# A change to a kernel

A Trainium2 kernel in raw Bass. Each change is traced through the code before it is run; then its result is given, and at the end why.

## The inputs

From the reference program:

~~~python
D_MODEL = 1024
BATCH = 1
SEQ = 256
DEPTH = 1
N_META = 16
POOL_WIDTH = D_MODEL // 2
POOL_WINDOWS = (2, 4, 8, 16)
POOL_GROUP = POOL_WIDTH // len(POOL_WINDOWS)
N_HEADS = 8
HEAD_DIM = 64
ATTN_WIDTH = N_HEADS * HEAD_DIM
Q_BLOCK = 128
RMS_EPS = 1e-6
IN_SIZES = (POOL_WIDTH, POOL_WIDTH, ATTN_WIDTH, ATTN_WIDTH, ATTN_WIDTH, ATTN_WIDTH, N_HEADS, D_MODEL, D_MODEL)
N_IN = 2 * POOL_WIDTH + 4 * ATTN_WIDTH + N_HEADS + 2 * D_MODEL
DEPTH_2 = 2
CHUNK = 64
EPS = 1e-6
N_A_LAYERS = DEPTH_2 // 2
N_B_LAYERS = DEPTH_2 - N_A_LAYERS
A_HEADS = 6
A_HEAD_DIM = 128
A_WIDTH = A_HEADS * A_HEAD_DIM
CONV_K = 4
B_HEADS = 6
QK_NOPE = 128
QK_ROPE = 64
V_HEAD = 128
Q_LORA = 256
KV_LORA = 256
B_WIDTH = B_HEADS * V_HEAD
ROPE_THETA = 10000.0
N_MEM = 256
MEM_HEADS = 4
MEM_HEAD_DIM = 64
MEM_WIDTH = MEM_HEADS * MEM_HEAD_DIM
D_FF = 2816
MIX_WIDTH = A_WIDTH + MEM_WIDTH
A_IN = 4 * A_WIDTH + 2 * A_HEADS + MEM_WIDTH
B_IN = Q_LORA + MEM_WIDTH
_drawn_inputs = setup_inputs
def setup_inputs(seed=0):
    out = dict(first_inputs(seed))
    for name, value in second_inputs(seed + 1).items():
        if name != "x":
            out[name + "_2"] = value
    return out
def setup_inputs(seed=0):
    import zlib
    import numpy as np
    out = dict(_drawn_inputs(seed))
    spreads = {}
    factors = {'norm_g': 4.756,
     'ffn1_norm_2': 4.481,
     'mix_norm_2': 3.507,
     'ffn2_norm_2': 5.605,
     'mem_norm_2': 8.0,
     'a_out_norm_2': 5.469,
     'b_q_norm_2': 8.0,
     'kv_in_norm_2': 8.0,
     'kv_lat_norm_2': 8.0,
     'final_norm_2': 2.814}
    for name, (base, spread) in spreads.items():
        noise = np.random.default_rng([zlib.crc32(name.encode()), seed]).standard_normal(out[name].shape)
        drawn = base * np.exp(spread * noise) if base else spread * noise
        out[name] = __import__('jax').numpy.asarray(drawn.astype(out[name].dtype))
    for name, factor in factors.items():
        out[name] = (out[name] * factor).astype(out[name].dtype)
    return out
~~~

## The kernel

This version passes the check below. Parts that the changes do not touch are left out, as marked.

~~~python
from contextlib import ExitStack
import numpy as np
import concourse.bass as bass
from concourse import mybir
F32 = mybir.dt.float32
F32R = mybir.dt.float32r
I32 = mybir.dt.int32
ALU = mybir.AluOpType
ACT = mybir.ActivationFunctionType
AX = mybir.AxisListType
P = 128
D = 1024
KC = D // P
SEQ = 256
# ... lines 15 to 19 left out
DH, DK = 6, 128
MEMH = 4
# ... lines 22 to 99 left out
STORES = (slice(0, 4), slice(4, 6), slice(6, 8))
FORGET, MEM_A, MEM_B, MLA, HEADS = 0, 8, 12, 16, 22
# ... lines 102 to 105 left out
SCALE = {"forget": HD1 ** -0.5, "mem_a": 64 ** -0.5, "mem_b": 64 ** -0.5, "mla": (128 + 64) ** -0.5}
def kind(a):
    return "forget" if a < MEM_A else "mem_a" if a < MEM_B else "mem_b" if a < MLA else "mla"
# ... lines 109 to 112 left out
def program(nc, dram, out):
    with ExitStack() as ctx:
        def place(name, at, shape, dtype=F32):
            return (nc.alloc_sbuf_tensor_at(name, list(shape), dtype, offset=at),
                    (at + int(np.prod(shape[1:])) * 4 + 31) // 32 * 32)
        x, at = place("x", (nc.sbuf_base + 31) // 32 * 32, [P, KC, SEQ])
        xg, at = place("xg", at, [P, 2, KC, TOK], F32R)
        xg_hi, xg_lo = xg[:, 0], xg[:, 1]
        at_raw = at
        raw, at = place("raw", at, [P, RAW, 2, UNIT])
        w_hi, at = place("w_hi", at, [P, RING, UNIT], F32R)
        w_lo, at = place("w_lo", at, [P, RING, UNIT], F32R)
        acc, at = place("acc", at, [P, TOK])
        sq, at = place("sq", at, [P, 2, TOK])
        root, at = place("root", at, [P, TOK])
        rstd, at = place("rstd", at, [P, TOK])
        rstd_mem, at = place("rstd_mem", at, [P, SEQ])
        par, at = place("par", at, [P, N_PARAM])
        const, at = place("const", at, [P, N_CONST])
        mem_k, at = place("mem_k", at, [P, 2, 2, SEQ])
        mem_v, at = place("mem_v", at, [P, 2, 2, SEQ])
        scaled, _ = place("scaled", at - 4 * 4 * 2 * SEQ, [P, KC, SEQ])
        cos, at = place("cos", at, [P, SEQ])
        sin, at = place("sin", at, [P, SEQ])
        small, at = place("small", at, [P, 96])
        free0 = at
        h_both, at = place("h_both", free0, [P, 2, FT, SEQ], F32R)
        h_hi, h_lo = h_both[:, 0], h_both[:, 1]
        mix_end = at
        spread_r, _ = place("spread_r", at, [P, 2, P])
        gate_n, at = place("gate_n", at, [P, 2, SEQ])
        gate_s, at = place("gate_s", at, [P, 2, SEQ])
        hid, at_kv = place("hid", at, [P, 2, SEQ])
        xk_hi, at = place("xk_hi", at_kv, [P, KC, SEQ], F32R)
        xk_lo, at = place("xk_lo", at, [P, KC, SEQ], F32R)
        assert at <= nc.sbuf_usable_end
        c_kv, at = place("c_kv", free0 + 10 * 4 * SEQ, [P, 2, SEQ])
        c_hi, at = place("c_hi", at, [P, 2, SEQ], F32R)
        c_lo, at = place("c_lo", at, [P, 2, SEQ], F32R)
        rot_k, at = place("rot_k", at, [P, 2, SEQ])
# ... lines 153 to 158 stand in the diff
        v1, at = place("v1", at, [P, 2, 4, 192])
        v_meta, at = place("v_meta", at, [P, 512])
        v_turn, at = place("v_turn", at, [P, 64])
        s_meta, at = place("s_meta", at, [P, 2, P])
        pt1, at = place("pt1", at, [P, 640])
        z_attn, at_z = place("z_attn", at, [P, 4, SEQ])
        turns4, _ = place("turns4", at, [P, 4, SEQ])
        z_pool, at_u = place("z_pool", at_z, [P, 4, SEQ])
        u1, at = place("u1", at_u, [P, 4, TOK])
        pooled, at_g = place("pooled", at, [P, 4, SEQ])
        gates, at_m = place("gates", at_g, [P, KC, 2, SEQ])
        mem_x, at_y = place("mem_x", at_m, [P, KC, SEQ])
        y1, at = place("y1", at_y, [P, 4, SEQ])
        assert at <= nc.sbuf_usable_end
        x0, at = place("x0", at_g, [P, KC, TOK])
        wf = par[:, 0:184]
        wf_hi, at = place("wf_hi", at, [P, 184], F32R)
        wf_lo, at = place("wf_lo", at, [P, 184], F32R)
        assert at <= at_m
        s1, at = place("s1", at_g, [P, 8, N_MASK1])
        pool_tmp, at = place("pool_tmp", at, [P, 2, TOK])
        assert at <= at_m
        sq_in, _ = place("sq_in", at_m, [P, KC, TOK])
        cb, at = place("cb", at_m, [P, 8, TOK])
        bias, at = place("bias", at, [P, 2, N_MASK1])
        assert at <= nc.sbuf_usable_end
        lf, at = place("lf", at_z, [8, SEQ + META])
        lf2, at = place("lf2", at, [8, SEQ + META])
        c8, at = place("c8", at, [8, TOK])
        assert at <= at_u
        pos, at = place("pos", at_u, [P, SEQ], I32)
        ang, at = place("ang", at, [P, SEQ])
        turn, at = place("turn", at, [P, SEQ])
        assert at <= at_u + 4 * 4 * TOK
        pool_hi, at = place("pool_hi", free0, [P, 4, SEQ], F32R)
        pool_lo, at = place("pool_lo", at, [P, 4, SEQ], F32R)
        assert at <= at_k1
        y_hi, at = place("y_hi", at_u, [P, 8, SEQ], F32R)
        assert at <= at_g
        y_lo, at = place("y_lo", at_k1, [P, 8, SEQ], F32R)
        mem_hi, at = place("mem_hi", at_g, [P, KC, SEQ], F32R)
        mem_lo, at = place("mem_lo", at, [P, KC, SEQ], F32R)
        gated, at = place("gated", at_z, [P, 2, 512])
        merged, at = place("merged", at_y, [P, 2, SEQ])
        kqv, at = place("kqv", free0, [P, 18, SEQ])
        gate_a, at = place("gate_a", at, [P, DH, SEQ])
        qm_a, at_w = place("qm_a", at, [P, 2, SEQ])
        cx, at = place("cx", at_w, [P, 2, SEQ + 4])
        cy, at = place("cy", at, [P, 2, SEQ])
        csq, at_b = place("csq", at, [P, 4, SEQ])
        inv_x, at = place("inv_x", at_w, [P, GROUPS, 3, P])
        inv_c, at = place("inv_c", at, [P, GROUPS, 3, P])
        rhs1, at_l = place("rhs1", at_w, [P, DH, P])
        vn1, at_l = place("vn1", at_l, [P, DH, P])
        assert max(at, at_l) <= at_b
        ba, at_c = place("ba", at_b, [38, SEQ])
        cols, at_s = place("cols", at_c, [P, 256])
        sp1, at = place("sp1", at_s, [38, SEQ])
        sp2, at = place("sp2", at, [38, SEQ])
        om_a, _ = place("om_a", at_s, [P, 2, SEQ])
        spread, at_d = place("spread", at, [P, DH, SEQ])
        p_a, at_p = place("p_a", at, [P, 2, 512])
        pt_a, at_p = place("pt_a", at_p, [P, 512])
        assert at_p <= at_d
        dec, at = place("dec", at_d, [P, DH, SEQ])
        at_n = at + DH * SEQ * 4
        inv_f, at = place("inv_f", at_d, [P, GROUPS, 3, P])
        inv_d, at = place("inv_d", at, [P, GROUPS, 3, P])
        d_t, at = place("d_t", at, [P, DH, 2, P])
        assert at <= at_n
        o_t, _ = place("o_t", at_d, [P, 2, DH, P])
        n_lo, at_a = place("n_lo", at_n, [P, DH, 2, P])
        state, at = place("state", at_n, [P, DH, P])
        vn0, at = place("vn0", at, [P, DH, P])
        a_t, at = place("a_t", at_a, [P, 2 * DH, P])
        assert at <= nc.sbuf_usable_end
        wba, at = place("wba", at_a, [P, 394])
        wba_hi, at = place("wba_hi", at, [P, 394], F32R)
        wba_lo, at = place("wba_lo", at, [P, 394], F32R)
        assert at <= nc.sbuf_usable_end
# ... lines 239 to 244 stand in the diff
        lat_hi, at = place("lat_hi", at, [P, 2, SEQ], F32R)
        lat_lo, at = place("lat_lo", at, [P, 2, SEQ], F32R)
        rot_s, at_s = place("rot_s", at, [P, 3, SEQ])
        qsq, _ = place("qsq", at, [P, 2, SEQ])
        cat_lo_b, at = place("cat_lo_b", at_s, [P, 8, SEQ], F32R)
        s_b, at = place("s_b", at, [P, 2, 512])
        pt_b, at = place("pt_b", at, [P, 512])
        qm_b, at = place("qm_b", at, [P, MEMH, SEQ])
        sq_b, _ = place("sq_b", at, [P, KC, SEQ])
        q_nope, at = place("q_nope", at, [P, 6, SEQ])
        q_rope, at = place("q_rope", at, [P, 3, SEQ])
        q_raw, _ = place("q_raw", at, [P, 3, SEQ])
        cat_hi_b, at = place("cat_hi_b", at, [P, 8, SEQ], F32R)
        assert at <= mix_end
        eps_c, one_c, half_c = small[:, 0:1], small[:, 1:2], small[:, 2:3]
        rc1, rcm = small[:, 4:7], small[:, 8:10]
        row_max, neg_max = small[:, 12:16], small[:, 16:20]
        row_sum, row_inv = small[:, 20:24], small[:, 24:28]
        q_var_c, q_scale, q_neg = small[:, 40:42], small[:, 42:44], small[:, 44:46]
        ba_col = cols[:, 0:76].rearrange("p (c r) -> p c r", c=2)
# ... lines 265 to 272 left out
        side = [ctx.enter_context(nc.psum_tensor(f"side{i}", [P, 512], F32)) for i in range(4)]
        def sem(name):
            return ctx.enter_context(nc.semaphore(name))
# ... lines 276 to 285 left out
        qsq_ready, q_summed, q_var, q_scaled, cleared, pair_done, raw_copied = (
            sem(n) for n in ("qsq_ready", "q_summed", "q_var", "q_scaled", "cleared", "pair_done", "raw_copied"))
# ... lines 288 to 296 left out
        probs_ready, pt_ready, pt_copied = sem("probs_ready"), sem("pt_ready"), sem("pt_copied")
        heads_done, o_copied = sem("heads_done"), sem("o_copied")
        q_cleared, v_cleared, c_out, c_in = sem("q_cleared"), sem("v_cleared"), sem("c_out"), sem("c_in")
        bias_ready, meta_done = sem("bias_ready"), sem("meta_done")
        v_out, v_in, v_meta_ready = sem("v_out"), sem("v_in"), sem("v_meta_ready")
        s_meta_ready = sem("s_meta_ready")
        pooled_ready, pool_hi_ready, pool_split = sem("pooled_ready"), sem("pool_hi_ready"), sem("pool_split")
        pool_taken = sem("pool_taken")
        act_z, y_done, y_hi_ready, y_split = sem("act_z"), sem("y_done"), sem("y_hi_ready"), sem("y_split")
        sum_done, merged_hi, merged_split = sem("sum_done"), sem("merged_hi"), sem("merged_split")
        x_new, half_added = sem("x_new"), sem("half_added")
        ang_ready, trig = sem("ang_ready"), sem("trig")
        silu_ready, hid_ready, h_hi_ready, h_ready = (
            sem("silu_ready"), sem("hid_ready"), sem("h_hi_ready"), sem("h_ready"))
        low_half, normed = sem("low_half"), sem("normed")
        conv0, conv_done, csilu, csq_ready, csum = (
            sem("conv0"), sem("conv_done"), sem("csilu"), sem("csq_ready"), sem("csum"))
        gate_silu, tap_done = sem("gate_silu"), sem("tap_done")
        ba_act, ba_dve, ba_t, col_act = (sem(n) for n in ("ba_act", "ba_dve", "ba_t", "col_act"))
        gram, decay_ready, n_ready, a_masked = (
            sem(n) for n in ("gram", "decay_ready", "n_ready", "a_masked"))
# ... lines 318 to 323 stand in the diff
        c_masked, x_ready, x_copied, joined, f_copied, first_ready, turned, second_ready = (
            sem(n) for n in ("c_masked", "x_ready", "x_copied", "joined", "f_copied", "first_ready", "turned",
                             "second_ready"))
        c_first, triangles_in, q_decayed = sem("c_first"), sem("triangles_in"), sem("q_decayed")
        rec_pe, rec_act, rec_dve = sem("rec_pe"), sem("rec_act"), sem("rec_dve")
        o_squared, o_summed, o_early, o_turned, o_gated = (
            sem(n) for n in ("o_squared", "o_summed", "o_early", "o_turned", "o_gated"))
        cat_hi_ready, cat_ready = sem("cat_hi_ready"), sem("cat_ready")
        lat_done, lat_hi_ready, lat_ready = sem("lat_done"), sem("lat_hi_ready"), sem("lat_ready")
        rope_ready = sem("rope_ready")
        scaled_ready, out_ready, stored = sem("scaled_ready"), sem("out_ready"), sem("stored")
        spread_ready, rows_ready = sem("spread_ready"), sem("rows_ready")
        ident = const[:, K_ID:K_ID + P]
        ones = const[:, K_ONE:K_ONE + P]
        rot = const[:, K_ROT:K_ROT + P]
        causal = const[:, K_CAUS:K_CAUS + P]
        def gain(name, m):
            return par[:, GAIN[name] + m:GAIN[name] + m + 1] if isinstance(m, int) else \
                par[:, bass.ds(m + GAIN[name], 1)]
        def piece(tensor, u, b, n=1):
            return tensor[:, u % RING, b * P:(b + n) * P]
        def score_parts(a):
            if kind(a) == "forget":
                return s1[:, a, :], (0, 144), (144, 272)
            if kind(a) == "mla":
                return s_b[:, a % 2, :], (0, 128), (128, 256)
            return (p_a if kind(a) == "mem_a" else s_b)[:, a % 2, :], (0, 256), (256, 256)
        def key_blocks(a):
            if kind(a) == "forget":
                return [(META, P, 0, side[1], 0, 0), (META + P, P, 1, side[1], 256, 256)]
            second = 1 if kind(a) == "mla" else 0
            return [(0, P, 0, side[1], 0, 0), (P, P, second, side[1], 256, 256)]
        def probs_t(a):
            return {"forget": pt1, "mem_a": pt_a}.get(kind(a), pt_b)
        def first_half(which):
            return 2 * FT * FFNS.index(which) - (2 * FFN_FIRST["b1"] if which == "b1" else 0) \
# ... lines 360 to 365 stand in the diff
            return side[g // 2][:, g % 2 * SEQ:(g % 2 + 1) * SEQ]
        def turned_bank(j):
            return (side[0], side[3], side[1])[j]
        def gram_bank(h):
            return (side[3], side[1], side[0])[h % 3]
        def packed(g):
            return main[3 - 3 * g]
        def product(g):
            return side[2 * g]
        def turn_bank(g):
            return side[3 - 2 * g]
        def by_three(bank):
            return bank[:, 0:3 * P].rearrange("p (h n) -> p h n", h=3)
        def heads_of(g):
            return slice(3 * g, 3 * g + 3)
        def triangle(level):
            return triangles[(level - 1) // 3][:, (level - 1) % 3, :].unsqueeze(1).to_broadcast([P, 3, P])
        def level_mask(level):
            mask = const[:, K_LEV + level * P:K_LEV + (level + 1) * P] if level < LEVELS - 1 else triangles[2][:, 1, :]
            return mask.unsqueeze(1).to_broadcast([P, 3, P])
        rec = (main[1], main[2], main[3], main[0])
# ... lines 387 to 395 left out
        def _(sp):
# ... lines 397 to 411 left out
            for j in range(2):
                half = slice(KC // 2 * j, KC // 2 * (j + 1))
# ... lines 414 to 432 left out
        def _(act):
# ... lines 434 to 438 left out
            def split_hi(u, off=0):
# ... lines 440 to 445 left out
                act.activation(w_hi[:, u % RING, 0:n], raw[:, s % RAW, u % 2, 0:n],
                               ACT.Copy).then_inc(hi_ready, 1)
# ... lines 448 to 455 left out
            def scale_hi(dst, src, g):
                act.activation(dst, src, ACT.Copy, scale=g).then_inc(xh_ready, 1)
            def root_of(name, n, width=D):
# ... lines 459 to 461 left out
                act.activation(root[:, 0:n], side[3][:, 0:n], ACT.Sqrt, bias=eps_c,
                               scale=1.0 / width).then_inc(root_ready, 1)
            def exps(a):
# ... lines 465 to 469 left out
                for t, (c, n) in enumerate(parts):
                    i = 2 * (a % 2) + t
                    act.activation(buf[:, c:c + n], src[:, c:c + n], ACT.Exp, bias=neg_max[:, i:i + 1],
                                   scale=q_scale[:, t:t + 1] if kind(a) == "mla" else SCALE[kind(a)], accum_out=row_sum[:, i:i + 1]).then_inc(exp_ready, 1)
            def copy_pt(a):
# ... lines 475 to 478 left out
                act.activation(probs_t(a)[:, 0:n], side[1][:, 0:n], ACT.Copy).then_inc(pt_copied, 1)
# ... lines 480 to 484 left out
            for k in range(KC):
                act.wait_ge(x0_in[k // (KC // 2)], 16)
                scale_hi(xg_hi[:, k, :], x0[:, k, :], gain("in1", k))
                if k == 0:
                    act.activation(wf_hi[:, :], wf, ACT.Copy).then_inc(small_hi, 1)
            act.wait_ge(first_in, 16)
            for i in range(2):
                half = slice(i * KC * P // 2, (i + 1) * KC * P // 2)
                act.activation(w_hi[:, 0, half], raw[:, 0, 0, half], ACT.Copy).then_inc((half_hi, hi_ready)[i], 1)
            for u in range(1, RING + 2):
                if u < 3:
                    rows = slice((u - 1) * KC // 2, u * KC // 2)
# ... lines 497 to 500 left out
            for u in range(40):
# ... lines 502 to 509 left out
                if u == POOL_AT:
                    act.wait_ge(pool_taken, 4)
                    act.activation(y_hi[:, 0:4, :], y1[:, :, :], ACT.Copy).then_inc(y_hi_ready, 1)
# ... lines 513 to 537 left out
                if u == 22:
                    act.wait_ge(pt_ready, 9)
                    act.activation(pt1[:, 384:640], side[1][:, 0:256], ACT.Copy).then_inc(pt_copied, 1)
                    act.wait_ge(scores_ready, 8)
                    act.dma_start(mem_x[:, :, :], dram["mem"]).then_inc(mem_in, 16)
                if u == 23:
                    act.wait_ge(pooled_ready, 4)
                    act.activation(pool_hi[:, :, :], pooled[:, :, :], ACT.Copy).then_inc(pool_hi_ready, 1)
# ... lines 546 to 551 left out
                if u == 27:
                    act.wait_ge(y_done, 1)
                    act.activation(y_hi[:, 4:8, :], y1[:, :, :], ACT.Copy).then_inc(y_hi_ready, 1)
# ... lines 555 to 565 left out
            for m in range(KC):
                act.wait_ge(sum_done, m + 1)
                act.activation(xg_hi[:, m, 0:SEQ], merged[:, m % 2, :], ACT.Copy).then_inc(merged_hi, 1)
# ... lines 569 to 583 left out
            def residual(m, t, c, name, i, per):
# ... lines 585 to 589 left out
                if name == "kv":
                    act.activation(xk_hi[:, row, :], x[:, row, :], ACT.Copy, scale=gain("kv", row))\
                       .then_inc(xk_half, 1)
                square(x[:, row, :], SEQ, c + m)
            def ffn(which):
# ... lines 595 to 602 left out
                def take_low(dst, n, i):
                    act.wait_ge(unit_used, u0 + n + 1 + i * 8)
                    act.activation(dst, main[(t0 + n) % 4][:, SEQ:2 * SEQ], ACT.Copy).then_inc(low_half, 1)
                def up(t, i=0):
# ... lines 607 to 623 left out
                    act.activation(h_hi[:, row, :], hid[:, t % 2, :], ACT.Copy).then_inc(h_hi_ready, 1)
# ... lines 625 to 641 left out
                else:
                    act.activation(root[:, 0:1], one_c, ACT.Sqrt, bias=eps_c)
                    for m in range(KC):
                        slot(u0 + 2 * m)
                        residual(m, FIRST_TILE["down_" + which], SQ0[then], then, 0, 0)
                        act.activation(scaled[:, m, :], x[:, m, :], ACT.Copy, scale=gain("end2", m)).then_inc(scaled_ready, 1)
# ... lines 648 to 657 left out
            act.activation(wba_hi[:, :], wba[:, :], ACT.Copy).then_inc(small_hi, 1)
            for t in range(26):
                if t < 25:
                    slot(u0 + t)
                if t < 18:
# ... lines 663 to 665 left out
                    act.activation(cy[:, t % 2, :], cx[:, t % 2, 3:3 + SEQ], ACT.Copy,
# ... lines 667 to 670 left out
                if 1 <= t <= 12:
                    act.wait_ge(csilu, t)
                    if t > 4:
                        act.wait_ge(csum, t - 4)
# ... lines 675 to 680 left out
                    act.activation(small[32:38, 30:31], par[32:38, C_ALOG:C_ALOG + 1], ACT.Exp).then_inc(ba_act, 1)
                    link(act.activation(sp2[32:38, :], sp2[32:38, :], ACT.Exp, scale=-1.0))
                    act.activation(sp2[32:38, :], sp2[32:38, :], ACT.Ln, bias=one_c[32:38, :]).then_inc(ba_act, 1)
                if t == 7:
                    act.wait_ge(ba_dve, 2)
                    act.dma_start(delta_rows, ba[32:38, :]).then_inc(rows_out, 16)
                if t == 8:
                    act.wait_ge(rows_out, 16)
                    act.dma_start(spread[:, :, :], delta_rows.rearrange("h n -> (h n)").partition_broadcast(P)
                                  .rearrange("p (h n) -> p h n", h=DH)).then_inc(spread_in, 16)
                if 11 <= t < 14:
                    if t == 11:
                        act.wait_ge(spread_in, 16)
                        act.wait_ge(col_copied, 3)
                    for h in (2 * t - 22, 2 * t - 21):
                        for c in range(2):
                            ins = act.activation(dec[:, h, c * P:(c + 1) * P], spread[:, h, c * P:(c + 1) * P],
                                                 ACT.Abs, bias=g_col[:, c, h:h + 1], scale=-1.0)
                    if t == 13:
                        link(ins)
                if t == 13:
# ... lines 702 to 707 stand in the diff
                    act.wait_ge(act_chain, local[0])
                    act.wait_ge(col_act, 1)
                    for i in range(3):
                        ins = act.activation(k_dec[j][:, i, :], side[1 + j][:, i * P:(i + 1) * P], ACT.Copy,
                                             scale=g_last[:, 3 * j + i:3 * j + i + 1])
                    ins.then_inc(kt_done, 1)
                if t == 18:
                    for g in range(GROUPS):
                        act.activation(dec[:, heads_of(g), :], dec[:, heads_of(g), :], ACT.Exp, scale=-1.0)\
                           .then_inc(decay_ready, 1)
                    act.activation(spread[:, :, P:SEQ], spread[:, :, P:SEQ], ACT.Exp).then_inc(late_ready, 1)
                if t in (20, 22, 24):
                    j = (t - 20) // 2
                    act.wait_ge(turned_v, j + 1)
                    act.wait_ge(kv_ready, 1)
                    for i in range(4):
                        h, c = 2 * j + i // 2, i % 2
                        ins = act.activation(kqv[:, 12 + h, c * P:(c + 1) * P], side[2][:, i * P:(i + 1) * P],
                                             ACT.Copy, scale=kv_scale[:, c, h:h + 1])
                    ins.then_inc(vt_done, 1)
            def copy_packed(g, level):
                act.wait_ge(first_ready, 2 * level - 1 + g)
                act.activation(inv_f[:, g, :, :], by_three(packed(g)), ACT.Copy).then_inc(f_copied, 1)
            for level in range(1, LEVELS):
                for g in range(GROUPS):
                    copy_packed(g, level)
                for g in range(GROUPS):
                    act.wait_ge(x_ready, 2 * level - 1 + g)
                    act.activation(inv_x[:, g, :, :], by_three(product(g)), ACT.Copy).then_inc(x_copied, 1)
# ... lines 737 to 739 left out
            def new_values(dst, j, seen):
                act.wait_ge(rec_pe, seen)
                act.activation(dst[:, 3 * j:3 * j + 3, :], rec[j][:, 0:3 * P], ACT.Copy).then_inc(rec_act, 1)
            def square_outputs(c, j):
                heads = slice(3 * j, 3 * j + 3)
# ... lines 745 to 769 left out
            def gate(j):
                pair = slice(2 * j, 2 * j + 2)
                act.activation(gate_a[:, pair, :], gate_a[:, pair, :], ACT.Silu).then_inc(gate_silu, 1)
            gate(0)
            act.wait_ge(o_copied, outputs_before(MEM_B))
            act.activation(cat_hi_a[:, 6:8, :], om_a[:, :, :], ACT.Copy).then_inc(cat_hi_ready, 1)
# ... lines 776 to 778 left out
            for j in range(3):
# ... lines 780 to 782 left out
                act.activation(cat_hi_a[:, 2 * j:2 * j + 2, :], gate_a[:, 2 * j:2 * j + 2, :], ACT.Copy)\
# ... lines 784 to 795 left out
            for t, tile in enumerate((FIRST_TILE["gu_b0"], FIRST_TILE["gu_b0_up"])):
# ... lines 797 to 803 left out
                act.activation(h_hi[:, t, :], hid[:, t, :], ACT.Copy).then_inc(h_hi_ready, 1)
                if t == 0:
                    act.wait_ge(lat_done, 2)
                    act.activation(c_hi[:, :, :], c_kv[:, :, :], ACT.Copy).then_inc(lat_hi_ready, 1)
            for j in range(2):
                slot(first_unit("w_knope") + j)
                if j == 0:
                    act.wait_ge(unit_used, first_unit("w_knope") + 1)
                    for h in range(3):
                        act.activation(k_nope[:, h, :], side[h][:, 0:SEQ], ACT.Copy).then_inc(k_taken, 1)
            for j in range(2):
                slot(first_unit("w_vmla") + j)
            act.activation(v_mla[:, 1, 0:512], side[0][:, :], ACT.Copy).then_inc(v_taken, 1)
            act.activation(v_mla[:, :, 512:768], side[1][:, :].rearrange("p (t n) -> p t n", t=2),
                           ACT.Copy).then_inc(v_taken, 1)
# ... lines 819 to 821 left out
            for j in range(2):
                slot(u0 + j)
                act.wait_ge(evac, FIRST_TILE["in_b"] + j + 1)
                act.activation(lat_hi[:, j, :], lat[:, j, :], ACT.Copy, scale=par[:, C_QLAT + j:C_QLAT + j + 1])\
# ... lines 826 to 829 left out
            def cat_hi(k, done):
                act.wait_ge(heads_done, done)
                act.activation(cat_hi_b[:, k, :], side[2][:, SEQ:2 * SEQ], ACT.Copy).then_inc(cat_hi_ready, 1)
# ... lines 833 to 835 left out
            for i in range(3):
                if i < 2:
                    act.wait_ge(unit_used, r0 + i + 1)
                act.activation(q_raw[:, i, :], main[(FIRST_TILE["qrope"] + i) % 4][:, 0:SEQ], ACT.Copy)\
                   .then_inc(raw_copied, 1)
            exps(MEM_B)
            slot(r0 + 1)
            exps(MEM_B + 1)
            copy_pt(MEM_B)
            slot(r0 + 2)
            exps(MEM_B + 2)
            copy_pt(MEM_B + 1)
            slot(r0 + 3)
            cat_hi(6, MEM_B + 2)
            exps(MEM_B + 3)
            copy_pt(MEM_B + 2)
            act.wait_ge(q_scaled, 1)
            exps(MLA)
            copy_pt(MEM_B + 3)
            exps(MLA + 1)
            cat_hi(7, MEM_B + 4)
# ... lines 857 to 885 left out
            act.activation(spread_r[:, 1, :], ident, ACT.Copy, scale=rstd[:, 1:2]).then_inc(spread_ready, 1)
        @block.vector
        def _(dve):
# ... lines 889 to 924 left out
            def row_maxima(a):
# ... lines 926 to 949 left out
                if kind(a) == "mla":
# ... lines 951 to 978 left out
            for i in range(2):
                half = slice(i * KC * P // 2, (i + 1) * KC * P // 2)
# ... lines 981 to 999 left out
            for u in range(40):
# ... lines 1001 to 1042 left out
                if u < 4:
# ... lines 1044 to 1046 left out
                    for i, rows in enumerate((slice(0, 64), slice(64, P))):
# ... lines 1048 to 1126 left out
            for j in range(KC):
                layer, part = j // 4, j % 4
# ... lines 1129 to 1134 left out
                if part < 2:
                    unit_done(first_unit("w_memkv") + j)
                    taken(mem_k[:, layer, part, :], t0 + j, rstd_mem[:, :]).then_inc(evac, 1)
                elif part == 3:
                    unit_done(first_unit("w_memkv") + j)
                    for i in range(2):
                        dve.tensor_scalar(mem_v[:, layer, i, :], main[(t0 + j - 1 + i) % 4][:, 0:SEQ],
# ... lines 1142 to 1280 left out
            for t in range(25):
# ... lines 1282 to 1292 left out
                else:
                    taken(qm_a[:, t - 18, :] if t < 20 else gate_a[:, t - 20, :], in_tile(t),
# ... lines 1295 to 1322 left out
                if t == 12:
                    dve.wait_ge(csum, 6)
# ... lines 1325 to 1329 left out
                if t == 16:
                    dve.wait_ge(csum, 12)
# ... lines 1332 to 1401 left out
            for j in range(2):
                heads = slice(3 * j, 3 * j + 3)
# ... lines 1404 to 1445 left out
            for t, tile in enumerate((FIRST_TILE["gu_b0"], FIRST_TILE["gu_b0_up"])):
# ... lines 1447 to 1463 left out
                if t == 0:
# ... lines 1465 to 1471 left out
                    for i, half in enumerate((slice(0, 64), slice(64, P))):
# ... lines 1473 to 1495 left out
            for j in range(2):
                unit_done(u0 + 2 + j)
                for i, half in enumerate((slice(0, 64), slice(64, P))):
# ... lines 1499 to 1503 left out
            dve.tensor_scalar(q_var_c, side[2][:, 0:2], 1.0 / (256 * SCALE["mla"] ** 2), EPS / SCALE["mla"] ** 2,
# ... lines 1505 to 1521 left out
            row_maxima(MEM_B)
            rotary(0)
            rotary(1)
            row_maxima(MEM_B + 1)
            normalise(MEM_B)
            split_lo(out0)
            queries(0)
            row_maxima(MEM_B + 2)
            normalise(MEM_B + 1)
# ... lines 1531 to 1536 left out
            normalise(MEM_B + 2)
# ... lines 1538 to 1540 left out
            row_maxima(MEM_B + 3)
            cat_lo(6, 5)
            normalise(MEM_B + 3)
# ... lines 1544 to 1605 left out
        def _(gp):
# ... lines 1607 to 1650 left out
            gp.wait_ge(mask_in, 16)
            gp.wait_ge(c_in, 16)
            for a in range(6):
                add_bias(a)
            gp.wait_ge(v_in, 16)
            gp.tensor_tensor(v_meta[:, :].rearrange("p (h n) -> p h n", h=8),
                             v_turn[:, :].unsqueeze(1).to_broadcast([P, 8, 64]),
                             const[:, K_BLK:K_BLK + 8].unsqueeze(2).to_broadcast([P, 8, 64]),
                             ALU.mult).then_inc(v_meta_ready, 1)
            pool(0)
            add_bias(6)
            pool(1)
            add_bias(7)
            pool(2)
            pool(3)
            gp.wait_ge(probs_ready, 16)
            for t in range(2):
                ins = gp.tensor_copy(s_meta[:, t, :].rearrange("p (h n) -> p h n", h=8),
                                     s1[:, :, 144 * t:144 * t + META])
            ins.then_inc(s_meta_ready, 1)
            gp.wait_ge(consts_set, 3)
# ... lines 1672 to 1677 stand in the diff
                                 causal.unsqueeze(1).to_broadcast([P, 2, P]), ALU.mult).then_inc(a_masked, 1)
            gp.wait_ge(late_ready, 1)
            gp.wait_ge(gram, DH)
            q_late = kqv[:, 6:12, P:SEQ]
            gp.tensor_tensor(q_late, q_late, spread[:, :, P:SEQ], ALU.mult).then_inc(q_decayed, 1)
            gp.wait_ge(triangles_in, 3 * 16)
            for level in range(1, LEVELS):
                for g in range(GROUPS):
                    if level == 1:
                        gp.wait_ge(second_ready, g + 1)
                        gp.wait_ge(joined, g + 1)
                    else:
                        gp.wait_ge(x_ready, 2 * (level - 1) - 1 + g)
                    gp.tensor_tensor(inv_c[:, g, :, :], n_lo[:, heads_of(g), 0, :], level_mask(level), ALU.mult)\
                      .then_inc(c_masked, 1)
            gp.wait_ge(o_summed, 1)
            gp.tensor_tensor(o_inv[:, 0, :], o_sum[:, 0, :], half[:, 0, :], ALU.pow).then_inc(o_rooted, 1)
            gp.wait_ge(o_rooted, 1)
            gp.tensor_tensor(o_t[:, 0], o_t[:, 0], o_inv[:, 0, :].unsqueeze(2).to_broadcast([P, DH, P]),
                             ALU.mult).then_inc(o_early, 1)
# ... lines 1698 to 1707 stand in the diff
        def _(pe):
            def bank_of(t, off=0):
                if t >= 4:
                    pe.wait_ge(evac, t - 3 + off)
                return main[t % 4]
            def triple(dst, a_hi, a_lo, b_hi, b_lo, first, last):
                pe.matmul(dst, a_hi, b_hi, start=first, stop=False)
                pe.matmul(dst, a_lo, b_hi, start=False, stop=False)
                return pe.matmul(dst, a_hi, b_lo, start=False, stop=last)
            def unit_begin(u, off=0):
                pe.wait_ge(lo_ready, u + 1 + off)
            def unit_end(ins):
                ins.then_inc(unit_used, 1)
            def project(u, dst, hi, lo, off=0, first=None, ready=xg_ready):
                unit_begin(u, off)
                for k in range(KC):
                    if first is not None:
                        pe.wait_ge(ready, first + k + 1)
                    ins = triple(dst, piece(w_hi, u, k), piece(w_lo, u, k), hi[:, k], lo[:, k], k == 0, k == KC - 1)
                unit_end(ins)
            xs_hi, xs_lo = xg_hi[:, :, 0:SEQ], xg_lo[:, :, 0:SEQ]
            def project_halves(u, bank, off=0, first=None):
                unit_begin(u, off)
                for k in range(KC):
                    if first is not None:
                        pe.wait_ge(xg_ready, first + k + 1)
                    pe.matmul(bank[:, :], piece(w_hi, u, k), xg[:, :, k, 0:SEQ], start=k == 0, stop=k == KC - 1,
                              skip_group_check=True)
                    ins = pe.matmul(bank[:, 0:SEQ], piece(w_lo, u, k), xs_hi[:, k], start=False, stop=k == KC - 1,
                                    skip_group_check=True)
                unit_end(ins)
            def norm_sum(name, n=SEQ):
                pe.wait_ge(acc_done, SQ0[name] + dict(NORMS)[name])
                if NORM[name] > 0:
                    pe.wait_ge(root_ready, NORM[name])
# ... lines 1743 to 1750 stand in the diff
                    pe.wait_ge(exp_ready, 2 * last + 2)
                elif last >= 0:
                    pe.wait_ge(rowmax_ready, last + 1)
                which, (_, *parts) = kind(a), score_parts(a)
                for t, (c, n) in enumerate(parts):
                    dst, q = score_bank(a)[:, c:c + n], slice(t * P, (t + 1) * P)
                    if which == "mla":
                        h = a - MLA
                        if t == 0:
                            pe.wait_ge(evac, FIRST_TILE[("qnope_first", "qnope_last")[h // 3]] + h % 3 + 1)
                        pe.matmul(dst, q_nope[:, h, q], k_nope[:, h, 0:n], start=True, stop=False)
                        ins = pe.matmul(dst, q_rope[:, h // 2, q], k_rope[:, h % 2, 0:n], start=False, stop=True)
                    elif which == "forget":
# ... lines 1764 to 1771 stand in the diff
                        ins = pe.matmul(dst, qm_b[:, h, q], mem_k[:, 1, h // 2, :], start=True, stop=True)
                ins.then_inc(scores_ready, 1)
            def turn_probs(a):
                pe.wait_ge(probs_ready, 2 * a + 2)
                if a > 0:
                    pe.wait_ge(pt_copied, copies_before(a))
                buf, *parts = score_parts(a)
                for key, keys, first, bank, col, _ in key_blocks(a):
                    for t in range(first, 2):
                        c = parts[t][0] + key
                        ins = pe.transpose(bank[0:keys, col + (t - first) * P:col + (t - first + 1) * P],
                                           buf[:, c:c + keys], ident)
                ins.then_inc(pt_ready, 1)
            def outputs(a):
                pe.wait_ge(pt_copied, copies_before(a + 1))
                which = kind(a)
                if which == "mem_a" and a % 2 == 0 and a > MEM_A:
                    pe.wait_ge(o_copied, outputs_before(a))
                if a == MEM_B:
                    pe.wait_ge(q_var, 1)
                if a == MEM_B + 2:
                    pe.wait_ge(cat_ready, 5)
# ... lines 1794 to 1810 stand in the diff
                pair, bank = a // 2, side[2 + a // 4]
                at_c = pair % 2 * SEQ
                for n, (_, _, first, _, _, col) in enumerate(key_blocks(a)):
                    ins = pe.matmul(bank[:, at_c + first * P:at_c + SEQ],
                                    v1[:, n, pair, 64 * (a % 2):64 * (a % 2) + P],
                                    pt1[:, col:col + (2 - first) * P],
                                    start=a % 4 == 0 and n == 0, stop=False, skip_group_check=True)
                ins.then_inc(heads_done, 1)
            def turn_meta():
                pe.wait_ge(pt_copied, 8)
                pe.wait_ge(s_meta_ready, 1)
                for t in range(2):
                    ins = pe.transpose(side[1][:, t * P:(t + 1) * P], s_meta[:, t, :], ident)
                ins.then_inc(pt_ready, 1)
            def meta_outputs():
                pe.wait_ge(pt_copied, 9)
                pe.wait_ge(v_meta_ready, 1)
                for pair in range(4):
                    ins = pe.matmul(side[2 + pair // 2][:, pair % 2 * SEQ:(pair % 2 + 1) * SEQ],
                                    v_meta[:, pair * P:(pair + 1) * P], pt1[:, 384:640],
                                    start=False, stop=True, skip_group_check=True)
# ... lines 1832 to 1834 left out
            for k in range(KC):
                pe.wait_ge(xg_ready, k + 1)
                w = slice(k * 8, k * 8 + P)
# ... lines 1838 to 1841 left out
            for u in range(40):
# ... lines 1843 to 1858 left out
                if 8 <= u < 12:
# ... lines 1860 to 1864 left out
                    for i, tok in enumerate((0, META, META + P)):
                        for kk in range(2):
                            k = 2 * j + kk
                            x_t = slice(tok, tok + P)
# ... lines 1869 to 1934 left out
            for layer in range(2):
                for j in range(2):
                    t = t0 + 4 * layer + j
                    project(u0 + 4 * layer + j, bank_of(t)[:, 0:SEQ], mem_hi, mem_lo, 0,
# ... lines 1939 to 1941 left out
                t = t0 + 4 * layer + 2
                banks = [bank_of(t + i) for i in range(2)]
                for j in range(2):
                    u = u0 + 4 * layer + 2 + j
                    unit_begin(u)
                    for i, bank in enumerate(banks):
                        for kk in range(4):
                            k, tok = 4 * j + kk, slice(i * P, (i + 1) * P)
# ... lines 1950 to 1952 left out
            def ffn(which):
# ... lines 1954 to 1967 left out
                with pe.Fori(0, 2) as i:
                    for m in range(4):
                        bank = bank_of(t0 + m, i * 4)
                        for j in range(2):
# ... lines 1972 to 1974 left out
                            for b in range(FT // 2):
                                k = j * (FT // 2) + b
                                pe.matmul(bank[:, :], piece(w_hi, u, b), h_both[:, :, k, :], start=k == 0,
                                          stop=k == FT - 1, skip_group_check=True)
                                ins = pe.matmul(bank[:, 0:SEQ], piece(w_lo, u, b), h_hi[:, k, :], start=False,
                                                stop=k == FT - 1, skip_group_check=True)
                            unit_end(ins)
            def mix_out(name, hi, lo, ready):
                order = sorted(range(KC), key=lambda k: ready[k])
# ... lines 1984 to 1994 left out
            chunks = (slice(0, P), slice(P, SEQ))
# ... lines 1996 to 1999 left out
            def three(dst, lhs, rhs, first=True):
                for i in range(3):
                    ins = pe.matmul(dst[:, i * P:(i + 1) * P], lhs(i), rhs(i), start=first, stop=True,
                                    skip_group_check=not first)
# ... lines 2004 to 2009 left out
            for t in range(24):
# ... lines 2011 to 2013 left out
                if t == 2:
                    bank = bank_of(BA_TILE)
                    pe.wait_ge(small_lo, 2)
                    for k in range(KC):
                        w = slice(k * 38, k * 38 + P)
# ... lines 2019 to 2021 left out
                if 4 <= t < 16:
# ... lines 2023 to 2030 left out
                    ins.then_inc(csum, 1)
# ... lines 2032 to 2220 left out
            for k in range(2):
                unit_begin(u0 + k)
                for dst, half, b, n in ((first_rows[:, :], 0, 0, 4), (side[0][:, :], 1, 0, 4),
                                        (side[1][:, 0:SEQ], 0, 4, 2), (side[1][:, SEQ:2 * SEQ], 1, 4, 2)):
                    tok = slice(half * P, (half + 1) * P)
# ... lines 2226 to 2228 left out
                    pe.matmul(dst, lhs_hi, v_hi, start=first, stop=False, skip_group_check=True)
                    pe.matmul(dst, lhs_lo, v_hi, start=False, stop=False, skip_group_check=True)
                    ins = pe.matmul(dst, lhs_hi, v_lo, start=False, stop=k == 1, skip_group_check=True)
# ... lines 2232 to 2259 left out
            def out_block(u, b, k, m):
                first, last = k == OUT_ROWS[0] and m % 2 == 0, k == OUT_LAST[-1]
                pe.matmul(out_tile[m], piece(w_hi, u, b), cat_hi_b[:, k, :], start=first, stop=False,
                          skip_group_check=True)
                pe.matmul(out_tile[m], piece(w_lo, u, b), cat_hi_b[:, k, :], start=False, stop=False,
                          skip_group_check=True)
                return pe.matmul(out_tile[m], piece(w_hi, u, b), cat_lo_b[:, k, :], start=False, stop=last,
                                 skip_group_check=True)
# ... lines 2268 to 2290 left out
            scores(MEM_B)
            rotary(1)
            scores(MEM_B + 1)
            queries(0)
            turn_probs(MEM_B)
            scores(MEM_B + 2)
            for i in range(3):
                rotate(FIRST_TILE["qrot"] + i, q_raw[:, i, :], FIRST_TILE["qrope"] + i + 1)
            outputs(MEM_B)
            turn_probs(MEM_B + 1)
            queries(1)
            scores(MEM_B + 3)
            outputs(MEM_B + 1)
            turn_probs(MEM_B + 2)
# ... lines 2305 to 2307 left out
            outputs(MEM_B + 2)
            turn_probs(MEM_B + 3)
            scores(MLA + 1)
            out_row(0, 1)
            outputs(MEM_B + 3)
# ... lines 2313 to 2333 left out
            for t in range(2):
                pe.matmul(side[3][:, t:t + 1], acc[:, t * P:(t + 1) * P], ones[:, 0:1], start=t == 0, stop=False,
                          skip_group_check=True)
            pe.wait_ge(sq_ready, c + 1)
            for t in range(2):
                ins = pe.matmul(side[3][:, t:t + 1], sq[:, c % 2, t * P:(t + 1) * P], ones[:, 0:1], start=False,
                                stop=True, skip_group_check=True)
# ... lines 2341 to 2404 left out
    for which, gu, down in (("a1", v["ffn1_w_gu_2"][0], v["ffn1_w_down_2"][0]),
                            ("a2", v["ffn2_w_gu_2"][0], v["ffn2_w_down_2"][0]),
                            ("b1", v["ffn1_w_gu_2"][1], v["ffn1_w_down_2"][1]),
                            ("b2", v["ffn2_w_gu_2"][1], v["ffn2_w_down_2"][1])):
# ... lines 2409 to 2454 left out
        first = (768, 0, 1536)[t // 6] + t % 6 * P
# ... lines 2456 to 2485 left out
~~~

## The check

Each version is built for the chip and then run in the instruction-level simulator with its race detector on. The run must end, and the outputs must be finite and agree with the reference within bounds. A version can fail by a data race, a semaphore race, a deadlock, NaN or inf, wrong values, a read of memory that it has not written, or a refusal by the build. The simulator fills memory that was never written with NaN and refuses most reads of bytes that still belong to an earlier tile.

## Change 1, to the kernel above

~~~diff
--- before.py
+++ after.py
@@ -153,6 +153,7 @@
         k_nope, at = place("k_nope", at_kv, [P, 6, SEQ])
         k_rope, at = place("k_rope", at, [P, 2, SEQ])
         v_mla, at = place("v_mla", at, [P, 2, 6 * P])
+        v_pad_b, at = place("v_pad_b", at, [P, 2, 2, 192])
         assert at <= nc.sbuf_usable_end
         qz, at_k1 = place("qz", free0, [P, 8, SEQ])
         k1, at = place("k1", at_k1, [P, 4, TOK])
@@ -239,6 +240,9 @@
         tails = [at_raw + (i * UNIT + KC * P) * 4 for i in range(2 * RAW)]
         k_dec = [place(f"k_dec{i}", tails[i], [P, 3, P])[0] for i in range(2)]
         triangles = [place(f"triangles{i}", tails[2 + i], [P, n, P])[0] for i, n in enumerate((3, 3, 2))]
+        v_pad_a = [place(f"v_pad_a{i}", tails[5 + i], [P, 2, 192])[0] for i in range(2)]
+        k_odd, at = place("k_odd", at_l, [P, 2, SEQ])
+        assert at <= at_b
         cat_hi_a, at = place("cat_hi_a", free0, [P, 8, SEQ], F32R)
         cat_lo_a, at = place("cat_lo_a", at, [P, 8, SEQ], F32R)
         lat, at = place("lat", free0, [P, 2, SEQ])
@@ -318,6 +322,7 @@
         rows_out, spread_in, last_ready, sums_ready, root_done, kv_ready, late_ready, vt_done, kt_done = (
             sem(n) for n in ("rows_out", "spread_in", "last_ready", "sums_ready", "root_done", "kv_ready",
                              "late_ready", "vt_done", "kt_done"))
+        v_padded, k_moved, k_padded = sem("v_padded"), sem("k_moved"), sem("k_padded")
         o_root_done, o_inv_ready = sem("o_root_done"), sem("o_inv_ready")
         o_reduced, o_rooted = sem("o_reduced"), sem("o_rooted")
         turned_v, turned_k = sem("turned_v"), sem("turned_k")
@@ -360,6 +365,8 @@
                 - (2 * FFN_FIRST["b1"] + 4 if which == "b2" else 0)
         def joined_halves(which, t, i=0):
             return which != "b2" or t >= 2 or not isinstance(i, int)
+        def heads_apart(v):
+            return v.rearrange("p (g i n) -> p g i n", i=2, n=64)
         def chunks_of(j):
             return [0, 1] if j == 0 else [j + 1] if j < KC - 1 else []
         def pool_tile(g):
@@ -702,6 +709,14 @@
                     act.wait_ge(last_ready, 1)
                     act.activation(e_g, g_col, ACT.Exp)
                     act.activation(g_last, g_last, ACT.Exp).then_inc(col_act, 1)
+                if t in (7, 8):
+                    for i in range(2):
+                        ins = act.activation(v_pad_a[t - 7][:, :, 128 * i:128 * i + 64],
+                                             heads_apart(mem_v[:, 0, t - 7, :])[:, :, i, :], ACT.Copy)
+                    ins.then_inc(v_padded, 1)
+                if t == 17:
+                    act.wait_ge(csum, 12)
+                    act.activation(k_odd[64:P, :, :], mem_k[64:P, 0, :, :], ACT.Copy).then_inc(k_moved, 1)
                 if t in (15, 16):
                     j = t - 15
                     act.wait_ge(turned_k, j + 1)
@@ -1672,6 +1687,14 @@
             half = half_c.to_broadcast([P, 12]).rearrange("p (c h) -> p c h", c=2)
             gp.wait_ge(sums_ready, 1)
             gp.tensor_tensor(k_root, sums[:, :, 0:6], half, ALU.pow).then_inc(root_done, 1)
+            for i in range(2):
+                gp.memset(v_pad_a[i][:, :, 64:P], 0.0).then_inc(k_padded, 1)
+            gp.wait_ge(csum, 12)
+            gp.memset(k_odd[0:64, :, :], 0.0).then_inc(k_padded, 1)
+            gp.wait_ge(k_moved, 1)
+            gp.wait_ge(k_padded, 3)
+            gp.memset(mem_k[64:P, 0, :, :], 0.0).then_inc(k_padded, 1)
+            gp.wait_ge(k_padded, 4)
             for h in range(DH):
                 gp.wait_ge(n_ready, h + 1)
                 gp.tensor_tensor(a_t[:, 2 * h:2 * h + 2, :], a_t[:, 2 * h:2 * h + 2, :],
@@ -1698,10 +1721,18 @@
             gp.wait_ge(evac, FIRST_TILE["krope"] + 1)
             gp.memset(k_rope[64:P, 0, :], 0.0).then_inc(cleared, 1)
             gp.memset(k_rope[0:64, 1, :], 0.0).then_inc(cleared, 1)
+            gp.wait_ge(cleared, 2)
+            gp.memset(v_pad_b[:, :, :, 64:P], 0.0).then_inc(cleared, 1)
+            for i in range(2):
+                for c in range(2):
+                    ins = gp.tensor_copy(v_pad_b[:, c, :, 128 * i:128 * i + 64],
+                                         heads_apart(mem_v[:, 1, c, :])[:, :, i, :])
+            ins.then_inc(cleared, 1)
+            gp.wait_ge(cleared, 4)
             gp.wait_ge(evac, FIRST_TILE["in_b"] + 1)
             gp.memset(qm_b[64:P, :, :].rearrange("p (g i) n -> p g i n", i=2)[:, :, 0, :], 0.0).then_inc(cleared, 1)
             gp.memset(qm_b[0:64, :, :].rearrange("p (g i) n -> p g i n", i=2)[:, :, 1, :], 0.0).then_inc(cleared, 1)
-            gp.wait_ge(cleared, 4)
+            gp.wait_ge(cleared, 6)
             gp.wait_ge(q_var, 1)
             gp.tensor_tensor(q_scale, q_var_c, half_c.to_broadcast([P, 2]), ALU.pow).then_inc(q_scaled, 1)
         @block.tensor
@@ -1743,8 +1774,11 @@
                 pe.matmul(side[3][:, 0:n], ones, acc[:, 0:n], start=True, stop=True).then_inc(ss_ready, 1)
             def scores(a):
                 last = a - 2 if a >= MEM_A else a - 1
+                if a == MEM_A:
+                    pe.wait_ge(k_padded, 4)
+                    pe.wait_ge(v_padded, 2)
                 if a == MEM_B:
-                    pe.wait_ge(cleared, 4)
+                    pe.wait_ge(cleared, 6)
                 if a == MEM_B + 1:
                     pe.wait_ge(root_ready, NORM["mix_b"] + 1)
                 if last >= 0 and kind(last).startswith("mem"):
@@ -1764,8 +1798,8 @@
                         ins = pe.matmul(dst, qz[:, a, q], k1[:, a // 2, 0:n], start=True, stop=True)
                     elif which == "mem_a":
                         h = a - MEM_A
-                        r = slice(64 * (h % 2), 64 * (h % 2) + 64)
-                        ins = pe.matmul(dst, qm_a[r, h // 2, q], mem_k[r, 0, h // 2, :], start=True, stop=True)
+                        k = k_odd[:, h // 2, :] if h % 2 else mem_k[:, 0, h // 2, :]
+                        ins = pe.matmul(dst, qm_a[:, h // 2, q], k, start=True, stop=True)
                     else:
                         h = a - MEM_B
                         pe.wait_ge(evac, FIRST_TILE["in_b"] + 3 + h // 2)
@@ -1794,17 +1828,18 @@
                 if which == "mla":
                     pe.wait_ge(cat_ready, 6 + a - MLA)
                 blocks = key_blocks(a)
-                width = P if which == "mla" else 64
-                r = 0 if which == "mla" else 64 * (a % 2)
+                first_head, last_head = which == "mla" or a % 2 == 0, which == "mla" or a % 2 == 1
                 for n, (key, keys, first, _, _, col) in enumerate(blocks):
                     if which == "mla":
                         v = v_mla[:, key // P, (a - MLA) * P:(a - MLA + 1) * P]
                     else:
-                        h, layer = (a - MEM_A, 0) if which == "mem_a" else (a - MEM_B, 1)
-                        v = mem_v[:, layer, key // P, h * 64:h * 64 + 64]
+                        h = (a - MEM_A) % MEMH
+                        v_pad = v_pad_a[key // P] if which == "mem_a" else v_pad_b[:, key // P]
+                        v = v_pad[:, h // 2, 64 * (h % 2):64 * (h % 2) + P]
                     q = (2 - first) * P
-                    ins = pe.matmul(side[2][r:r + width, SEQ + first * P:2 * SEQ], v, probs_t(a)[0:keys, col:col + q],
-                                    start=n == 0, stop=n == len(blocks) - 1)
+                    ins = pe.matmul(side[2][:, SEQ + first * P:2 * SEQ], v, probs_t(a)[0:keys, col:col + q],
+                                    start=n == 0 and first_head, stop=n == len(blocks) - 1 and last_head,
+                                    skip_group_check=True)
                 ins.then_inc(heads_done, 1)
             def forget_outputs(a):
                 pe.wait_ge(pt_copied, a + 1)
~~~

### Trace

1. The hunks, in the diff's order.
- `v_pad_b` [P, 2, 2, 192] is placed after `v_mla`: 3072 bytes more in the `at_kv` region.
- `v_pad_a0/1` [P, 2, 192] go at `tails[5]`, `tails[6]` inside `raw`; `k_odd` [P, 2, SEQ] goes at `at_l`, after `vn1`.
- New semaphores `v_padded`, `k_moved`, `k_padded`; helper `heads_apart`.
- ScalarE: at t = 7, 8 it copies `mem_v[:, 0]` into `v_pad_a`; at t = 17 it copies `mem_k[64:P, 0]` into `k_odd`.
- GpSimd, layer a: it zeroes the middle of `v_pad_a`, `k_odd[0:64]` and `mem_k[64:P, 0]`.
- GpSimd, layer b: one memset and four copies into `v_pad_b`; `cleared` now ends at 6.
- TensorE `scores`: new waits; `mem_a` scores contract over 128 partitions.
- TensorE `outputs`: a head pair accumulates over all 128 partitions of `side[2][:, 256:512]`.

2. Does the space hold? `at_kv` already carries `xk_hi` and `xk_lo`, 8192 + 8192 = 16384 bytes, under a passing assert. The new chain is 6144 + 2048 + 6144 + 3072 = 17408, which is 1024 more. `sbuf_usable_end` is not printed, so the total cannot be formed.
`k_odd`: `at_l` = `at_w` + 3072 + 3072 = `at_w` + 6144, ending at + 8192. `at_b` = `at_w` + 2080 (`cx`) + 2048 (`cy`) + 4096 (`csq`) = + 8224. The assert holds by 32 bytes.
`tails[5]` and `tails[6]` need `RAW` of at least 4; `RAW` and `UNIT` are left out. Each tail already holds a 1536-byte tensor, the size of `v_pad_a`.

3. What else lives in the bytes of `k_odd`? `csq` spans `at_w` + 4128 to 8224, 1024 bytes a slot, so `k_odd` covers the last 32 bytes of slot 1, slot 2 and most of slot 3. Both writers of `k_odd` wait first on `csum` 12, which TensorE increments for `4 <= t < 16`, twelve times. That orders them behind the last reader of `csq`.
`inv_x` and `inv_c` start at `at_w`. `heads_of(g)` takes three of six heads, so `GROUPS` is 2 and each is 2·3·128·4 = 3072 bytes: they end at + 6144, exactly where `k_odd` begins. No overlap.

4. Is `mem_k[64:P, 0]` zeroed before it is saved? GpSimd runs `gp.wait_ge(k_moved, 1)` before that memset, and `k_moved` sits on the copying activation. `k_padded` counts 1, 2 (pads), 3 (`k_odd`), then `gp.wait_ge(k_padded, 3)`, then 4. TensorE waits for 4, the final value, which only all four increments meet. `v_padded` reaches 2 at t = 8 and is waited at 2.

5. Can the new GpSimd waits close a cycle? GpSimd now needs `csum` 12 and `k_moved` before its `a_masked` work. `csum` needs ScalarE's squares for t ≤ 12. `k_moved` comes at t = 17, before `decay_ready` at t = 18, and `a_masked` waits on `n_ready`. `root_done` is incremented ahead of the new block. The printed ScalarE waits up to t = 17 name nothing that GpSimd issues after the block; the rest are left out.

6. Values of the `mem_a` scores. h = 0: `qm_a[:, 0]` against `mem_k[:, 0, 0]` with rows 64 to 127 zero gives the even head only. h = 1: `k_odd[:, 0]` has rows 0 to 63 zero and rows 64 to 127 from the original. h = 3 uses `k_odd[:, 1]`. `qm_a` is written over all partitions by `taken(qm_a[:, t - 18, :] ...)`, so the zero rows multiply finite data.

7. Layout of the padded values. `heads_apart` maps column g·128 + i·64 + n to head 2g + i. The copy puts i = 0 at columns 0 to 63 and i = 1 at 128 to 191; `64:P` is zero. An even head reads 0 to 127, (values, zeros); an odd head reads 64 to 191, (zeros, values). All 192 columns are written. `(a - MEM_A) % MEMH` gives 0 to 3 for a = 8 to 11 and for a = 12 to 15. The two writers of `v_pad_a` touch disjoint columns.

8. Accumulation in `side[2]`. For a = 8, n = 0 has `start` and writes all 128 partitions; n = 1 and both matmuls of a = 9 add. The Trainium skill, page PSUM — Partial Sum Buffer, states that another group's first matmul in the same bank and 32-partition quadrant clears the written-bits and makes the open group's next matmul without `start` overwrite. Does a start land in `side[2]` between the two heads? Between `outputs(MEM_B)` and `outputs(MEM_B + 1)` stand `turn_probs` (into `side[1]`), `queries(1)` and `scores(MEM_B + 3)`. Between `outputs(MEM_B + 2)` and `outputs(MEM_B + 3)` stand lines 2305 to 2307, `scores(MLA + 1)` and `out_row(0, 1)`. `score_bank`, the banks of `queries` and `out_tile`, and the whole `mem_a` order are left out. The q-variance sum in `side[2][:, 0:2]` is finished first: `outputs(MEM_B)` waits on `q_var` 1.

9. Does the odd head now write partitions that a reader holds? `cat_hi(6, MEM_B + 2)` reads the full 128 partitions after both heads, and `outputs(MEM_B + 2)` waits on `cat_ready` 5. For `mem_a` the wait on `o_copied` applies only to even a, consistent with one copy a pair; the copying lines are left out. For `mla` both flags are true, so start and stop are as before.

10. `cleared` in layer b. The `k_rope` memsets give 1, 2; `gp.wait_ge(cleared, 2)`; the `v_pad_b` memset gives 3; the last copy gives 4; `gp.wait_ge(cleared, 4)`; the `qm_b` memsets give 5, 6. TensorE waits for 6 at `scores(MEM_B)`, ahead of `outputs(MEM_B)`. Each waited value is a fence with nothing later in flight. Three copies carry no increment; the Trainium skill, page GPSIMD Engine Reference, gives each core its own 16 partitions and completion only when all eight finish, and each core takes its share in turn. Another waiter on `cleared` with an old count could sit in left-out lines.

11. Who last held the bytes of `v_pad_b`? It spans `at_kv` + 14336 to 17408. `xk_lo` spans + 8192 to 16384 at 1024 bytes a row, so the overlap is rows 6 and 7. `k_rope`, + 6144 to 8192, overlaps `xk_hi` rows 6 and 7 and is cleared after `gp.wait_ge(evac, FIRST_TILE["krope"] + 1)`. The `v_pad_b` writes follow the same wait. A projection reads hi and lo of a row in one `triple`, so a last reader of `xk_lo` row 7 also reads `xk_hi` row 7, and that wait covers both. The last 1024 bytes fall on older regions (`y1`, `a_t` or `wba` depending on left-out sizes), used in earlier phases.

12. Are the sources ordered? `mem_v` and `mem_k` are written by VectorE with `evac` increments in the memory-projection phase. GpSimd's wait on a later `evac` value covers layer b. ScalarE at t = 7 follows `csilu` and `ba_dve` waits. `scaled` aliases these 8192 bytes but is written in the final `ffn` branch. Whether weight loads reach `tails[5]`, `tails[6]` during this phase depends on left-out lines.

13. Weighing. No printed line yields a fault. The open points are the 1024 bytes of growth, the tail slots 5 and 6, and a start in `side[2]` inside a pair, all decided by unprinted lines. The riskiest printed access is the GpSimd write of `v_pad_b` over `xk_lo`, closed by `gp.wait_ge(evac, FIRST_TILE["krope"] + 1)`. The version should pass.

Verdict before the run: it passes the check (chance of passing: 62 in 100).

### Result

The version passed the check.

## Why change 1 passed

A near version failed with a data race:

~~~text
RaceCondition: Serialization hazard (Pool instruction with Q7 core 0 writing SBUF partitions 64-79 then Pool instruction with Q7 core 4 writing SBUF partitions 64-79): the earlier instruction is Pool instruction #73 and engine Pool is only synchronized with Pool instructions through #72 when the current instruction issues; two Q7 cores both reading, or both writing, the same 16 SBUF partitions at the same time can corrupt data and hang the Pool engine (seen on trn2 hardware). Make the Pool engine wait for the earlier instruction's completion before it issues the current one.
Earlier instruction:
[cut]
~~~

From that version to this one:

~~~diff
--- before.py
+++ after.py
@@ -1695,4 +1695,5 @@
             gp.wait_ge(k_padded, 3)
             gp.memset(mem_k[64:P, 0, :, :], 0.0).then_inc(k_padded, 1)
+            gp.wait_ge(k_padded, 4)
             for h in range(DH):
                 gp.wait_ge(n_ready, h + 1)
@@ -1721,4 +1722,5 @@
             gp.memset(k_rope[64:P, 0, :], 0.0).then_inc(cleared, 1)
             gp.memset(k_rope[0:64, 1, :], 0.0).then_inc(cleared, 1)
+            gp.wait_ge(cleared, 2)
             gp.memset(v_pad_b[:, :, :, 64:P], 0.0).then_inc(cleared, 1)
             for i in range(2):
@@ -1727,4 +1729,5 @@
                                          heads_apart(mem_v[:, 1, c, :])[:, :, i, :])
             ins.then_inc(cleared, 1)
+            gp.wait_ge(cleared, 4)
             gp.wait_ge(evac, FIRST_TILE["in_b"] + 1)
             gp.memset(qm_b[64:P, :, :].rearrange("p (g i) n -> p g i n", i=2)[:, :, 0, :], 0.0).then_inc(cleared, 1)
~~~

The weak place is GpSimd, where the change puts 64-partition and 128-partition instructions side by side. The deciding rule comes from the message: two Q7 cores must not both write, or both read, the same 16 partitions at once, so the later instruction waits for the earlier one's completion.

The message has core 0 writing partitions 64-79, then core 4. The likely pair is `gp.memset(mem_k[64:P, 0, :, :], 0.0)` and the full-width `gp.tensor_tensor` on `a_t`. `gp.wait_ge(k_padded, 3)` covers everything before that memset, which fits "through #72", while no printed line makes `n_ready` cover the memset itself, which would be #73. `gp.wait_ge(k_padded, 4)` closes this.

`gp.wait_ge(cleared, 2)` parts `k_rope[64:P, 0, :]` from the full-width `v_pad_b` memset. `gp.wait_ge(cleared, 4)` parts the full-width copies from `qm_b[64:P, :, :]`. Removing either alone is not run. The original kernel had these `k_rope` and `qm_b` memsets with nothing full-width between them, and its wait on `cleared` stood before the `q_scale` instruction.

The message says that the fault was seen on trn2 hardware.

The trace in hindsight. No step reached the core hazard. Step 10 came closest, listing `gp.wait_ge(cleared, 2)` and `gp.wait_ge(cleared, 4)`, but only as counting fences; step 4 skipped `gp.wait_ge(k_padded, 4)`.

Step 2 is false in "Each tail already holds a 1536-byte tensor": `tails[0]` to `tails[3]` do, `tails[4]` holds 2·128·4 = 1024 bytes, `tails[5]` and `tails[6]` held no tensor that a printed line places. Step 8 is false in putting lines 2305 to 2307 between `outputs(MEM_B + 2)` and `outputs(MEM_B + 3)`: they stand before `outputs(MEM_B + 2)`, and its list leaves out `turn_probs(MEM_B + 3)`, which writes `side[1]`. Step 10's "each core its own 16 partitions" is false as a fixed map: the cores are counted from the operand's start partition, and the message has core 0 writing 64-79; the copies are safe because all span 128 partitions.

Steps 2, 3, 5, 8, 9, 11 and 12 rested on left-out lines. The pass settles the 1024 bytes of growth and, in the simulator, both tails and accumulation in `side[2]`.

To carry over. When a change adds GpSimd instructions, compare the partition range of each with its GpSimd neighbours: where one on `64:P` meets a 128-partition one, in either order and even on different tensors, check that between them stands a wait that covers the earlier instruction's completion, or an explicit drain.
